# A change to a kernel

A Trainium2 kernel in raw Bass for eight cores. Each change is traced through the code before it is run; then its result is given, and at the end why.

## The inputs

From the reference program:

~~~python
D_MODEL = 1024
BATCH = 8
SEQ = 2048
DEPTH = 1
CHUNK = 64
Q_BLOCK = 128
HEAD_DIM = 64
N_HEADS_DIFF = D_MODEL // 256
DIFF_V_DIM = 2 * HEAD_DIM
N_HEADS_CHUNK = D_MODEL // 128
LEFT_CHUNKS = 8
BAND = (LEFT_CHUNKS + 1) * CHUNK
REL_CLIP = 128
N_MEM = 256
N_HEADS_MEM = 4
MEM_HEAD_DIM = D_MODEL // N_HEADS_MEM
D_FF = 4 * D_MODEL
ROPE_THETA = 10000.0
LN_EPS = 1e-5
NEG_INF = -1e30
DEEPNORM_ALPHA = (2.0 * DEPTH) ** 0.25
DEEPNORM_BETA = (8.0 * DEPTH) ** -0.25
W_DIFF_QK = N_HEADS_DIFF * 2 * HEAD_DIM
W_DIFF_V = N_HEADS_DIFF * DIFF_V_DIM
W_CHUNK = N_HEADS_CHUNK * HEAD_DIM
MIX_WIDTH = W_DIFF_V + W_CHUNK
IN_SPLITS = [W_DIFF_QK, W_DIFF_QK, W_DIFF_V, W_CHUNK, W_CHUNK, W_CHUNK]
IN_WIDTH = sum(IN_SPLITS)
def setup_inputs(seed: int = 0) -> dict:
    key = jax.random.key(seed)
    ks = jax.random.split(key, 24)
    f32 = jnp.float32
    beta = DEEPNORM_BETA
    x = jax.random.normal(ks[0], (BATCH, SEQ, D_MODEL), f32)
    mem = jax.random.normal(ks[1], (BATCH, N_MEM, D_MODEL), f32)
    start = jax.random.randint(ks[2], (BATCH, 1), 0, 64, dtype=jnp.int32) * CHUNK
    positions = (start + jnp.arange(SEQ, dtype=jnp.int32)[None, :]).astype(jnp.int32)
    col_scale = jnp.concatenate([
        jnp.ones((2 * W_DIFF_QK,), f32), jnp.full((W_DIFF_V,), beta, f32),
        jnp.ones((2 * W_CHUNK,), f32), jnp.full((W_CHUNK,), beta, f32)])
    w_in = jax.random.normal(ks[3], (DEPTH, D_MODEL, IN_WIDTH), f32) * (D_MODEL ** -0.5) * col_scale
    diff_lambda = jax.random.normal(ks[4], (DEPTH, 4, HEAD_DIM), f32) * 0.1
    subln_g = 1.0 + 0.02 * jax.random.normal(ks[5], (DEPTH, DIFF_V_DIM), f32)
    rel_bias = 0.2 * jax.random.normal(ks[6], (DEPTH, N_HEADS_CHUNK, 2 * REL_CLIP + 1), f32)
    w_o = jax.random.normal(ks[7], (DEPTH, MIX_WIDTH, D_MODEL), f32) * (MIX_WIDTH ** -0.5) * beta
    ln1_g = 1.0 + 0.02 * jax.random.normal(ks[8], (DEPTH, D_MODEL), f32)
    ln1_b = 0.02 * jax.random.normal(ks[9], (DEPTH, D_MODEL), f32)
    w_mq = jax.random.normal(ks[10], (DEPTH, D_MODEL, D_MODEL), f32) * (D_MODEL ** -0.5)
    w_mk = jax.random.normal(ks[11], (DEPTH, D_MODEL, D_MODEL), f32) * (D_MODEL ** -0.5)
    w_mv = jax.random.normal(ks[12], (DEPTH, D_MODEL, D_MODEL), f32) * (D_MODEL ** -0.5) * beta
    w_mo = jax.random.normal(ks[13], (DEPTH, D_MODEL, D_MODEL), f32) * (D_MODEL ** -0.5) * beta
    ln2_g = 1.0 + 0.02 * jax.random.normal(ks[14], (DEPTH, D_MODEL), f32)
    ln2_b = 0.02 * jax.random.normal(ks[15], (DEPTH, D_MODEL), f32)
    w_up = jax.random.normal(ks[16], (DEPTH, D_MODEL, D_FF), f32) * (D_MODEL ** -0.5) * beta
    w_down = jax.random.normal(ks[17], (DEPTH, D_FF, D_MODEL), f32) * (D_FF ** -0.5) * beta
    ln3_g = 1.0 + 0.02 * jax.random.normal(ks[18], (DEPTH, D_MODEL), f32)
    ln3_b = 0.02 * jax.random.normal(ks[19], (DEPTH, D_MODEL), f32)
    return {"x": x, "mem": mem, "positions": positions, "w_in": w_in,
            "diff_lambda": diff_lambda, "subln_g": subln_g, "rel_bias": rel_bias,
            "w_o": w_o, "ln1_g": ln1_g, "ln1_b": ln1_b,
            "w_mq": w_mq, "w_mk": w_mk, "w_mv": w_mv, "w_mo": w_mo,
            "ln2_g": ln2_g, "ln2_b": ln2_b, "w_up": w_up, "w_down": w_down,
            "ln3_g": ln3_g, "ln3_b": ln3_b}
~~~

## The kernel

This version passes the check below. Parts that the changes do not touch are left out, as marked.

~~~python
import math
from contextlib import ExitStack
import numpy as np
import ml_dtypes
import concourse.bass as bass
import concourse.mybir as mybir
from concourse.bass_utils import run_bass_kernel_spmd
F32 = mybir.dt.float32
BF16 = mybir.dt.bfloat16
I32 = mybir.dt.int32
AF = mybir.ActivationFunctionType
ALU = mybir.AluOpType
S_LEN = 2048
D = 1024
NT = 16
NG = 4
KC = 8
ALPHA = 2.0 ** 0.25
LAMBDA_INIT = 0.8 - 0.6 * math.exp(0.0)
LN_EPS = 1e-5
MASK_NEG = -1.0e4
CW1 = 6.28125
CW2 = 2.0 * math.pi - 6.28125
TWO_PI = 2.0 * math.pi
ARENA_BYTES = 210944
DIFF_UNITS = [(g, h, i) for g in range(8) for h in range(4) for i in range(g + 1)]
def chunk_kts(G):
    return list(range(max(0, 4 * G - 4), 4 * G + 4))
def chunk_geom(G, kt):
    q0 = G * 512
    return max(0, q0 - 128 * kt), min(640, q0 + 512 - 128 * kt)
def psum_plan():
    plan = {}
    used = [0] * 8
    turn = [0]
    def take(key, b=None):
        if b is None:
            b = turn[0] % 8
            turn[0] += 1
        used[b] += 1
        plan[key] = (b, used[b])
    for t in range(NT):
        take(("xtr", t))
        take(("va", t))
    for t in range(NT):
        take(("vb", t))
    for c in range(8, 16):
        for g in range(NG):
            take(("qk", c, g))
    for half in range(2):
        last = None
        for c in range(4 * half, 4 * half + 4):
            for g in range(NG):
                take(("qk", c, g))
                if last is not None:
                    take(("perm",) + last)
                last = (c, g)
        take(("perm",) + last)
    for n, (g, h, i) in enumerate(DIFF_UNITS):
        take(("ds", n), 2 * (n % 2))
        if i == g:
            take(("do", g, h), 4)
    for g in range(8):
        take(("dt", g), 6)
    n = 0
    for hp in range(4):
        for G in range(NG):
            for kt in chunk_kts(G):
                take(("cs", hp, G, kt), 2 + 2 * (n % 3))
                n += 1
            for i in range(2):
                take(("co", hp, G, i), i)
    turn[0] = 0
    def proj_ln(name):
        for j in range(2):
            for t in range(NT):
                take((name, j, t))
                if j == 1 and t >= 4:
                    take((name + "tr", t - 4))
        for t in range(NT - 4, NT):
            take((name + "tr", t))
    proj_ln("wo")
    for mt in range(2):
        take(("memtr", mt))
    for c in range(8):
        for g in range(NG):
            take(("qm", c, g))
    for c in range(8):
        take(("km", c))
    for j in range(2):
        for mt in range(2):
            take(("vm", j, mt))
    def cross_s(i):
        for mt in range(2):
            take(("xs", i, mt))
    cross_s(0)
    for i in range(16):
        if i < 15:
            cross_s(i + 1)
        take(("xz", i))
        for ec in range(2):
            take(("xo", i, ec))
    proj_ln("mo")
    def up(fg, g):
        for fc in range(4):
            take(("up", fg, fc, g))
    def down(fg, t):
        for half in range(2):
            take(("dn", fg, t, half))
    for fg in range(8):
        if fg < 7:
            for g in range(NG):
                up(fg, g)
            for t in range(NT):
                down(fg, t)
        else:
            up(fg, 0)
            for g in range(NG):
                if g + 1 < NG:
                    up(fg, g + 1)
                for t in range(4 * g, 4 * g + 4):
                    down(fg, t)
    return plan, used
def build_program():
    nc = bass.Bass("TRN2", target_bir_lowering=False)
    def din(name, shape, dt=F32):
        return nc.dram_tensor(name, list(shape), dt, kind="ExternalInput").ap()
    x_d = din("x", [S_LEN, D])
    mem_d = din("mem", [256, D])
    pos_d = din("posb", [128, S_LEN], I32)
    w_in_d = din("w_in", [D, 3072])
    w_o_d = din("w_o", [D, D])
    w_mq_d = din("w_mq", [D, D])
    w_mk_d = din("w_mk", [D, D])
    w_mv_d = din("w_mv", [D, D])
    w_mo_d = din("w_mo", [D, D])
    w_up_d = din("w_up", [D, 4096])
    w_dn_d = din("w_down", [4096, D])
    lam_d = din("lamb", [128, 256])
    subg_d = din("subg", [128, 128])
    bt_d = din("bt", [8, 128, 256])
    btc_d = din("btc", [128, 16])
    lnp_d = din("lnp", [3, 2, 128, D])
    cf_d = din("cf32", [128, 8])
    cb_d = din("cbf", [128, 256], BF16)
    out_d = nc.dram_tensor("out", [S_LEN, D], F32, kind="ExternalOutput").ap()
    plan, _ = psum_plan()
    with ExitStack() as st:
        AR = st.enter_context(nc.sbuf_tensor("arena", [128, ARENA_BYTES // 4], F32))
        PSALL = st.enter_context(nc.psum_tensor("psall", [128, 8 * 512], F32))
        PS = [PSALL[:, i * 512:(i + 1) * 512] for i in range(8)]
        def pspair(b0):
            return PSALL[:, b0 * 512:(b0 + 2) * 512].rearrange("p (t n) -> p t n", t=2)
        def sem(name):
            return st.enter_context(nc.semaphore(name))
        top = [0]
        def f32(n):
            a = (top[0] + 31) // 32 * 32
            top[0] = a + 4 * n
            assert top[0] <= ARENA_BYTES, top[0]
            return AR[:, a // 4:a // 4 + n]
        def bf16(n):
            return f32(n // 2).bitcast(BF16)
# ... lines 164 to 168 left out
        ACTT = actt_flat.rearrange("p (c t) -> p c t", c=KC)
# ... lines 170 to 179 left out
        QKT = bf16(16 * S_LEN).rearrange("p (c t) -> p c t", c=16)
        VA = bf16(NT * 4 * 130).rearrange("p (t h e) -> p t h e", t=NT, h=4)
        VB = bf16(NT * 8 * 128).rearrange("p (t h e) -> p t h e", t=NT, h=8)
# ... lines 183 to 191 left out
        BT = bt_flat.rearrange("p (h j) -> p h j", h=8)
# ... lines 193 to 207 left out
        X = f32(NT * D).rearrange("p (t n) -> p t n", t=NT)
        GB = f32(2 * D).rearrange("p (a n) -> p a n", a=2)
# ... lines 210 to 214 left out
        QMT = bf16(KC * S_LEN).rearrange("p (c t) -> p c t", c=KC)
        KMT = bf16(KC * 256).rearrange("p (c t) -> p c t", c=KC)
        MEMT = bf16(KC * 256).rearrange("p (c t) -> p c t", c=KC)
        VM = bf16(2 * D).rearrange("p (t n) -> p t n", t=2)
        MB = bf16(2 * D).rearrange("p (t n) -> p t n", t=2)
# ... lines 220 to 271 left out
        def wcols(k):
            return ring[k % 3].rearrange("p (k n) -> p k n", k=8)
        def wrows(k):
            return ring[k % 3].rearrange("p (k n) -> p k n", k=4)
        turn_of = {}
        n_turn = 80 + NT
        for key in ([("memtr", mt) for mt in range(2)] + [("qm", c, g) for c in range(8) for g in range(NG)]
                    + [("km", c) for c in range(8)] + [("vm", j, mt) for j in range(2) for mt in range(2)]):
            n_turn += 1
            turn_of[key] = "act" if n_turn % 2 else "dve"
        cross_groups = [(h, G) for h in range(4) for G in range(NG)]
        block = st.enter_context(nc.Block())
# ... lines 284 to 315 left out
        def _(e):
            def piece(k):
                if k >= 3:
                    b, u = plan[last_of[k - 3]]
                    e.wait_ge(full[b], u)
                kind, w_d, off = pieces[k]
                if kind == "c":
                    dst, src = wcols(k), w_d[:, off:off + 512]
                else:
                    dst, src = wrows(k), w_d[off:off + 512, :]
                e.dma_start(out=dst, in_=src.rearrange("(k p) n -> p k n", p=128)).then_inc(s_w[k % 3], 16)
            def beta(ln, t):
                if ln == 2 and t % 2 == 1:
                    e.wait_ge(s_nrm, 2 * NT + t + 1)
                    e.tensor_tensor(X[:, t, :], X[:, t, :], GB[:, 0, :], ALU.mult).then_inc(s_gamp, 1)
                    e.wait_ge(s_gamp, (t + 1) // 2)
                else:
                    e.wait_ge(s_gam, NT * ln + t + 1 if ln < 2 else 2 * NT + t // 2 + 1)
                if t == 0:
                    e.wait_ge(s_gb, 16 * (ln + 1))
                e.tensor_tensor(X[:, t, :], X[:, t, :], GB[:, 1, :], ALU.add).then_inc(s_aff, 1)
# ... lines 337 to 339 left out
                    e.wait_ge(full[b], u)
                e.dma_start(out=xb[t % 2], in_=x_d[t * 128:(t + 1) * 128, :]).then_inc(s_xb[t % 2], 16)
                if t == 0:
                    piece(0)
                if t == 2:
                    piece(1)
                    piece(2)
            for k in range(3, 10):
                piece(k)
            for t in range(NT):
                beta(0, t)
            e.dma_start(out=MB, in_=mem_d.rearrange("(t p) n -> p t n", p=128)).then_inc(s_mem, 16)
            for k in range(10, 18):
                piece(k)
            for t in range(NT):
                beta(1, t)
            for k in range(18, 32):
                piece(k)
            for t in range(NT):
                beta(2, t)
        @block.tensor
        def _(e):
            def bank(key):
                b, u = plan[key]
                if u > 1:
                    e.wait_ge(free[b], u - 1)
                return b
            def piece(k):
                e.wait_ge(s_w[k % 3], 16 * (k // 3 + 1))
            def gemm(key, lhs, rhs, cols, nk=KC):
                b = bank(key)
                for kc in range(nk):
                    i = e.matmul(PS[b][:, 0:cols], lhs(kc), rhs(kc), start=kc == 0, stop=kc == nk - 1)
                i.then_inc(full[b], 1)
            def feature_major(key, w, c, g):
                gemm(key, lambda kc: w[:, kc, c * 128:(c + 1) * 128],
                     lambda kc: ACTT[:, kc, g * 512:(g + 1) * 512], 512)
            def token_major(key, w, t):
                gemm(key, lambda kc: ACTT[:, kc, t * 128:(t + 1) * 128], lambda kc: w[:, kc, :], 512)
            def transposes(key, src):
                b = bank(key)
                pb = PS[b][:].bitcast(BF16)
                for c in range(KC):
                    i = e.transpose(pb[:, c * 128:(c + 1) * 128], src[:, c * 128:(c + 1) * 128], ident)
                i.then_inc(full[b], 1)
            e.wait_ge(s_cb, 16)
            for t in range(NT):
                e.wait_ge(s_xb[t % 2], 16 * (t // 2 + 1))
                transposes(("xtr", t), xb[t % 2])
                if t == 0:
                    piece(0)
                b, u = plan["xtr", t]
                e.wait_ge(free[b], u)
                token_major(("va", t), wcols(0), t)
            piece(1)
            for t in range(NT):
                token_major(("vb", t), wcols(1), t)
            for k in (2, 3):
                piece(k)
                for c in range(4):
                    for g in range(NG):
                        feature_major(("qk", 4 * k + c, g), wcols(k), c, g)
            def rotate(c, g):
                n = c * NG + g
                b2 = bank(("perm", c, g))
                e.wait_ge(s_q16, n + 1)
                e.matmul(PS[b2][:], perm, q16[n % 2], start=True, stop=True).then_inc(full[b2], 1)
            for half in range(2):
                piece(4 + half)
                for n in range(16):
                    c, g = 4 * half + n // NG, n % NG
                    feature_major(("qk", c, g), wcols(4 + half), c % 4, g)
                    if n:
                        rotate(4 * half + (n - 1) // NG, (n - 1) % NG)
                rotate(4 * half + 3, 3)
            e.wait_ge(s_rope, 32)
            e.wait_ge(s_ones, 3)
            def diff_scores(n):
                g, h, i = DIFF_UNITS[n]
                b = bank(("ds", n))
                for k in range(2):
                    kt = 2 * i + k
                    a = 128 if i == g and k == 1 else 0
                    for t in range(2):
                        rows = slice(t * 64, (t + 1) * 64)
                        m = e.matmul(PS[b + t][:, 256 * k:256 * k + 256 - a], QKT[rows, 4 + h, kt * 128:(kt + 1) * 128],
                                     QKT[rows, h, g * 256 + a:g * 256 + 256], start=True, stop=True)
                m.then_inc(full[b], 1)
            def diff_values(n):
                g, h, i = DIFF_UNITS[n]
                bo = bank(("do", g, h)) if i == 0 else 4
                b, u = plan["ds", n]
                e.wait_ge(free[b], u)
                if i == g:
                    e.wait_ge(s_msk, 4 * g + h + 1)
                for k in range(2):
                    for q in range(2):
                        if i == g and k > q:
                            continue
                        c = 256 * k + 128 * (q - k if i == g else q)
                        for t in range(2):
                            m = e.matmul(PS[bo + t][:, q * 129:(q + 1) * 129], ptp[n % 3][:, t, c:c + 128],
                                         VA[:, 2 * i + k, h, 0:129], start=i == 0 and k == 0 and q == 0, stop=False,
                                         skip_group_check=True)
                if i == g:
                    m.then_inc(full[bo], 1)
            def diff_back(g):
                b = bank(("dt", g))
                pb = PS[b][:].bitcast(BF16)
                e.wait_ge(s_y16, g + 1)
                for h in range(4):
                    for q in range(2):
                        m = e.transpose(pb[:, h * 256 + q * 128:h * 256 + q * 128 + 128], y16[g % 2][:, q, h, :], ident)
                m.then_inc(full[b], 1)
            for b in range(8):
                u = max([v[1] for k, v in plan.items() if v[0] == b and k[0] in ("qk", "perm", "vb")])
                e.wait_ge(free[b], u)
            diff_scores(0)
            for n, (g, h, i) in enumerate(DIFF_UNITS):
                if n + 1 < len(DIFF_UNITS):
                    diff_scores(n + 1)
                diff_values(n)
                if g and h == 2 and i == g:
                    diff_back(g - 1)
            diff_back(7)
            def chunk_scores(hp, G, kt):
                b = bank(("cs", hp, G, kt))
                j0, j1 = chunk_geom(G, kt)
                for i in range(2):
                    rows = slice(i * 64, i * 64 + 64)
                    m = e.matmul(PS[b + i][:, 0:j1 - j0], QKT[rows, 12 + hp, kt * 128:(kt + 1) * 128],
                                 QKT[rows, 8 + hp, 128 * kt + j0:128 * kt + j1], start=True, stop=True)
                m.then_inc(full[b], 1)
            def chunk_values(hp, G, kt, n, first, last):
                b, u = plan["cs", hp, G, kt]
                j0, j1 = chunk_geom(G, kt)
                c0 = 128 * kt + j0 - G * 512
                if first:
                    for i in range(2):
                        bank(("co", hp, G, i))
                e.wait_ge(free[b], u)
                for i in range(2):
                    h = 2 * hp + i
                    m = e.matmul(PS[i][:, c0:c0 + j1 - j0], VB[:, kt, h, :],
                                 ptp[n % 3][:, i, 0:j1 - j0], start=first, stop=False, skip_group_check=True)
                    if last:
                        m.then_inc(full[i], 1)
            for key in (("ds", 142), ("ds", 143), ("do", 7, 3), ("dt", 7)):
                b, u = plan[key]
                e.wait_ge(free[b], u)
            n = 0
            for hp in range(4):
                for G in range(NG):
                    kts = chunk_kts(G)
                    for kt in kts[:2]:
                        chunk_scores(hp, G, kt)
                    for i, kt in enumerate(kts):
                        if i + 2 < len(kts):
                            chunk_scores(hp, G, kts[i + 2])
                        chunk_values(hp, G, kt, n, i == 0, i == len(kts) - 1)
                        n += 1
            def proj_ln(name, k0):
                ln = ("wo", "mo").index(name)
                def back(t):
                    e.wait_ge(s_cast, NT * ln + t + 1)
                    transposes((name + "tr", t), xs16[t % 2])
                for j in range(2):
                    piece(k0 + j)
                    for t in range(NT):
                        token_major((name, j, t), wcols(k0 + j), t)
                        if j == 1 and t >= 4:
                            back(t - 4)
                for t in range(NT - 4, NT):
                    back(t)
            b, u = plan["co", 3, 3, 1]
            e.wait_ge(free[0], plan["co", 3, 3, 0][1])
            e.wait_ge(free[b], u)
            for b in range(2, 8, 2):
                u = max(v[1] for k, v in plan.items() if v[0] == b and k[0] in ("cs", "ds", "do", "dt"))
                e.wait_ge(free[b], u)
            proj_ln("wo", 6)
            e.wait_ge(s_mem, 16)
            for mt in range(2):
                transposes(("memtr", mt), MB[:, mt, :])
            for t in range(NT):
                b, u = plan["wotr", t]
                e.wait_ge(free[b], u)
            for j in range(2):
                piece(8 + j)
                for c in range(4):
                    for g in range(NG):
                        feature_major(("qm", 4 * j + c, g), wcols(8 + j), c, g)
            for mt in range(2):
                b, u = plan["memtr", mt]
                e.wait_ge(free[b], u)
            for j in range(2):
                w = wcols(10 + j)
                piece(10 + j)
                for c in range(4):
                    gemm(("km", 4 * j + c), lambda kc: w[:, kc, c * 128:(c + 1) * 128],
                         lambda kc: MEMT[:, kc, :], 256)
            for j in range(2):
                w = wcols(12 + j)
                piece(12 + j)
                for mt in range(2):
                    gemm(("vm", j, mt), lambda kc: MEMT[:, kc, mt * 128:(mt + 1) * 128],
                         lambda kc: w[:, kc, :], 512)
            for c in range(8):
                b, u = plan["qm", c, 3]
                e.wait_ge(free[b], u)
                b, u = plan["km", c]
                e.wait_ge(free[b], u)
            for j in range(2):
                for mt in range(2):
                    b, u = plan["vm", j, mt]
                    e.wait_ge(free[b], u)
            def cross_scores(i):
                h, G = cross_groups[i]
                for mt in range(2):
                    gemm(("xs", i, mt), lambda dc: KMT[:, 2 * h + dc, mt * 128:(mt + 1) * 128],
                         lambda dc: QMT[:, 2 * h + dc, G * 512:(G + 1) * 512], 512, 2)
            def cross_values(i):
                h, G = cross_groups[i]
                for mt in range(2):
                    b, u = plan["xs", i, mt]
                    e.wait_ge(free[b], u)
                gemm(("xz", i), lambda mt: ones_bf, lambda mt: ptm[(2 * i + mt) % 4], 512, 2)
                for ec in range(2):
                    gemm(("xo", i, ec), lambda mt: VM[:, mt, h * 256 + ec * 128:h * 256 + (ec + 1) * 128],
                         lambda mt: ptm[(2 * i + mt) % 4], 512, 2)
            cross_scores(0)
            for i in range(16):
                if i < 15:
                    cross_scores(i + 1)
                cross_values(i)
            for i in range(16):
                for ec in range(2):
                    b, u = plan["xo", i, ec]
# ... lines 578 to 582 left out
            def up(fg, g):
                for fc in range(4):
                    feature_major(("up", fg, fc, g), wcols(16 + 2 * fg), fc, g)
            def down(fg, t):
                e.wait_ge(s_sq, 16 * fg + 4 * (t // 4) + 4)
                w = wrows(17 + 2 * fg)
                for half in range(2):
                    gemm(("dn", fg, t, half), lambda fc: hts[fg % 2][:, fc, t * 128:(t + 1) * 128],
                         lambda fc: w[:, fc, half * 512:(half + 1) * 512], 512, 4)
            for fg in range(8):
                piece(16 + 2 * fg)
                if fg < 7:
# ... lines 595 to 597 left out
                    for t in range(NT):
                        down(fg, t)
                else:
                    up(fg, 0)
                    piece(17 + 2 * fg)
# ... lines 603 to 608 left out
        def _(e):
            order = [0]
            def step(i):
                i.then_inc(s_ac, 1)
                order[0] += 1
            def from_bank(key):
                b, u = plan[key]
                e.wait_ge(full[b], u)
                return b
            def evac(key, dst, src=lambda b: PS[b][:]):
                b = from_bank(key)
                e.copy(dst, src(b)).then_inc(free[b], 1)
            def evac_t(key, dst):
                b = from_bank(key)
                e.copy(dst, PS[b][:].bitcast(BF16).rearrange("p (c t) -> p c t", c=KC)).then_inc(free[b], 1)
            for t in range(NT):
# ... lines 625 to 642 left out
            def diff_exp(n):
                g, h, i = DIFF_UNITS[n]
                b = from_bank(("ds", n))
                w = 384 if i == g else 512
                e.activation(ptp[n % 3][:, :, 0:w], pspair(b)[:, :, 0:w], AF.Exp, scale=0.125).then_inc(free[b], 1)
            def diff_rstd(g):
                e.wait_ge(s_ss, g + 1)
                step(e.activation(rsd[g % 2], ssd[g % 2], AF.Ln, scale=1.0 / 128.0, bias=epsc))
                e.wait_ge(s_ac, order[0])
                e.activation(rsd[g % 2], rsd[g % 2], AF.Exp, scale=-0.5).then_inc(s_rs, 1)
            e.wait_ge(s_cf, 16)
            for n, (g, h, i) in enumerate(DIFF_UNITS):
                if g and h == 1 and i == 0:
                    diff_rstd(g - 1)
                diff_exp(n)
            diff_rstd(7)
            b, u = plan["dt", 7]
            e.wait_ge(free[b], u)
            n = 0
            nb = 0
            g = 0
            for hp in range(4):
                for G in range(NG):
                    for kt in chunk_kts(G):
# ... lines 667 to 669 left out
                        if j0 < 256:
                            nb += 1
                            e.wait_ge(s_bias, nb)
                        i = e.activation(ptp[n % 3][:, :, 0:w_plain], pspair(b)[:, :, 0:w_plain], AF.Exp, scale=0.125)
                        if w_plain < w_all:
                            i = e.activation(ptp[n % 3][:, :, w_plain:w_all], pspair(b)[:, :, w_plain:w_all], AF.Exp,
                                             scale=0.125, bias=maskb2)
                        i.then_inc(free[b], 1)
# ... lines 678 to 685 left out
            def ln_scale(ln, t):
                k = t % 3 if ln == 0 else (NT * ln + t) % 3
                mv = stats_t[:, k * 20 + 12:k * 20 + 14]
                rstd = stats_t[:, k * 20 + 14:k * 20 + 15]
# ... lines 690 to 699 left out
            def ln_cast(ln, t):
                e.wait_ge(s_aff, NT * ln + t + 1)
                if t >= 2:
                    b, u = plan[("wotr", "motr")[ln], t - 2]
                    e.wait_ge(full[b], u)
                e.copy(xs16[t % 2], X[:, t, :]).then_inc(s_cast, 1)
            def ln_back(ln, t):
                evac_t((("wotr", "motr")[ln], t), ACTT[:, :, t * 128:(t + 1) * 128])
            def norm(ln):
                for t in range(NT + 4):
                    if t >= 4:
                        ln_back(ln, t - 4)
                    if 3 <= t < NT + 3:
                        ln_cast(ln, t - 3)
                    if 1 <= t < NT + 1:
                        ln_scale(ln, t - 1)
            norm(0)
            def shared(key, dst, cols=512):
                if turn_of[key] == "act":
                    evac(key, dst, lambda b: PS[b][:, 0:cols])
            for mt in range(2):
                if turn_of["memtr", mt] == "act":
# ... lines 722 to 730 left out
            def cross_exp(i):
                for mt in range(2):
                    b = from_bank(("xs", i, mt))
                    if i >= 2:
                        bo, u = plan["xo", i - 2, 1]
                        e.wait_ge(full[bo], u)
                    e.activation(ptm[(2 * i + mt) % 4], PS[b][:], AF.Exp, scale=1.0 / 16.0).then_inc(free[b], 1)
            cross_exp(0)
            for i in range(16):
# ... lines 740 to 742 left out
                if i >= 2:
                    bo, u = plan["xo", i - 2, 1]
                    e.wait_ge(free[bo], u)
                e.activation(rzm[i % 2], PS[b][:], AF.Ln).then_inc(free[b], 1)
                e.wait_ge(free[b], plan["xz", i][1])
# ... lines 748 to 750 left out
            def relu(fg, g, n):
                for fc in range(4):
                    b = from_bank(("up", fg, fc, g))
                    if n >= 3:
                        e.wait_ge(s_sq, n - 2)
                    e.activation(rl[n % 3], PS[b][:], AF.Relu).then_inc(free[b], 1)
                    n += 1
                return n
            for fg in range(8):
                if fg < 7:
                    for g in range(NG):
                        n = relu(fg, g, n)
                else:
                    n = relu(fg, 0, n)
                    for g in range(NG):
# ... lines 766 to 771 left out
        @block.vector
        def _(e):
            order = [0]
            def step(i):
                i.then_inc(s_dv, 1)
                order[0] += 1
            def ordered():
                e.wait_ge(s_dv, order[0])
            def from_bank(key):
                b, u = plan[key]
                e.wait_ge(full[b], u)
                return b
            e.memset(ones_bf, 1.0).then_inc(s_ones, 1)
            e.memset(VA[:, :, :, 128:129], 1.0).then_inc(s_ones, 1)
            e.memset(VB[:, :, :, 64:128], 1.0).then_inc(s_ones, 1)
            pf, kf, ki = scr[0], scr[2], scr[3].bitcast(I32)
            e.wait_ge(s_cf, 16)
            for g in range(NG):
                cs = slice(g * 512, (g + 1) * 512)
                e.wait_ge(s_pos, 16 * (g + 1))
                if g:
                    e.wait_ge(s_tab, g)
                e.tensor_copy(pf, posi).then_inc(s_posu, 1)
                e.wait_ge(s_posu, g + 1)
                step(e.tensor_scalar(kf, pf, invf_lo, None, ALU.mult))
                ordered()
                step(e.scalar_tensor_tensor(pf, pf, invf, kf, ALU.mult, ALU.add))
                for which, tab in ((0, sin_t), (1, cos_t)):
                    ang = tab[:, cs]
                    ordered()
                    step(e.tensor_scalar(ang, pf, 0.0 if which == 0 else math.pi / 2, None, ALU.add))
                    ordered()
                    step(e.tensor_scalar(kf, ang, 1.0 / TWO_PI, None, ALU.mult))
                    ordered()
                    step(e.tensor_copy(ki, kf))
                    ordered()
                    step(e.tensor_copy(kf, ki))
                    ordered()
                    step(e.scalar_tensor_tensor(ang, kf, -CW1, ang, ALU.mult, ALU.add))
                    ordered()
                    step(e.scalar_tensor_tensor(ang, kf, -CW2, ang, ALU.mult, ALU.add))
                    ordered()
                    step(e.tensor_scalar(kf, ang, math.pi, -TWO_PI, ALU.is_gt, ALU.mult))
                    ordered()
                    step(e.tensor_tensor(ang, ang, kf, ALU.add))
                    ordered()
                    step(e.tensor_scalar(kf, ang, -math.pi, TWO_PI, ALU.is_lt, ALU.mult))
                    ordered()
                    i = e.tensor_tensor(ang, ang, kf, ALU.add)
                    if which == 0:
                        step(i)
                    else:
                        i.then_inc(s_tab, 1)
            e.wait_ge(s_sin, 2)
            step(e.tensor_scalar(sin_t, sin_t, sgn, None, ALU.mult))
            ordered()
            for n in range(32):
                c, g = n // NG, n % NG
                cs = slice(g * 512, (g + 1) * 512)
                b = from_bank(("qk", c, g))
                if n:
                    e.wait_ge(s_rope, n)
                else:
                    e.wait_ge(s_tab, NG)
                e.wait_ge(s_q16, n + 1)
                e.tensor_tensor(scr[0], PS[b][:], cos_t[:, cs], ALU.mult).then_inc(free[b], 1)
                b2 = from_bank(("perm", c, g))
                e.tensor_tensor(scr[1], PS[b2][:], sin_t[:, cs], ALU.mult).then_inc(free[b2], 1)
                e.wait_ge(free[b2], plan["perm", c, g][1])
                e.tensor_tensor(QKT[:, c, cs], scr[0], scr[1], ALU.add).then_inc(s_rope, 1)
            e.wait_ge(s_btin, 16)
            e.wait_ge(s_btcin, 16)
            for h in range(8):
                step(e.tensor_scalar(BT[:, h, :], BT[:, h, :], btc_all[:, h:h + 1], None, ALU.subtract))
            ordered()
            e.tensor_scalar(bt_flat, bt_flat, 8.0, None, ALU.mult).then_inc(s_bt, 1)
            e.wait_ge(s_lamin, 16)
            lp2 = lp.rearrange("p (a d) -> p a d", a=2)
            l4 = lamt.rearrange("p (a d) -> p a d", a=4)
            neglam, e1, e2 = smallf[:, 0:1], smallf[:, 1:2], smallf[:, 2:3]
            step(e.tensor_tensor(lp2[:, 0, :], l4[:, 0, :], l4[:, 1, :], ALU.mult))
            step(e.tensor_tensor(lp2[:, 1, :], l4[:, 2, :], l4[:, 3, :], ALU.mult))
            ordered()
            e.reduce_sum(e1, lp2[:, 0, :], mybir.AxisListType.X).then_inc(s_le, 1)
            e.reduce_sum(e2, lp2[:, 1, :], mybir.AxisListType.X).then_inc(s_le, 1)
            e.wait_ge(s_lx, 2)
            step(e.scalar_tensor_tensor(neglam, e2, -LAMBDA_INIT, e1, ALU.add, ALU.subtract))
            e.wait_ge(s_gin, 16)
            step(e.tensor_scalar(gbc, gbc, 1.0 - LAMBDA_INIT, None, ALU.mult))
            ordered()
            ov = pspair(4)
            rz = rzd[:, 0:4].rearrange("p (t q) -> p t q", t=2)
            rzn = rzd[:, 4:6]
            def diff_mask(n):
                b, u = plan["ds", n]
                e.wait_ge(free[b], u)
                p32 = ptp[n % 3][64:128, :, :].bitcast(F32).rearrange("p t (k n) -> p t k n", k=2)
                e.memset(p32[:, :, :, 0:32], 0.0).then_inc(s_msk, 1)
            def diff_combine(g, h):
                b = from_bank(("do", g, h))
                y = yb[g % 2]
                ordered()
                step(e.reciprocal(rz, ov[:, :, 0:258].rearrange("p t (q e) -> p t q e", q=2)[:, :, :, 128]))
                ordered()
                step(e.tensor_scalar(rzn, rz[:, 1, :], neglam, None, ALU.mult))
                for q in range(2):
                    step(e.tensor_scalar(y[:, q, h, :], ov[:, 0, q * 129:q * 129 + 128], rz[:, 0, q:q + 1], None, ALU.mult))
                ordered()
                for q in range(2):
                    m = e.scalar_tensor_tensor(y[:, q, h, :], ov[:, 1, q * 129:q * 129 + 128], rzn[:, q:q + 1],
                                               y[:, q, h, :], ALU.mult, ALU.add)
                    if q == 0:
                        step(m)
                m.then_inc(free[b], 1)
            def diff_sums(g):
                b, u = plan["do", g, 3]
                e.wait_ge(free[b], u)
                yf = yb[g % 2].rearrange("p q h e -> p (q h e)")
                step(e.tensor_tensor(ysq, yf, yf, ALU.mult))
                ordered()
                e.reduce_sum(ssd[g % 2], ysq.rearrange("p (x e) -> p x e", x=8), mybir.AxisListType.X).then_inc(s_ss, 1)
            def diff_norm(g):
                e.wait_ge(s_rs, g + 1)
                if g >= 2:
                    b, u = plan["dt", g - 2]
                    e.wait_ge(full[b], u)
                for q in range(2):
                    for h in range(4):
                        m = e.scalar_tensor_tensor(y16[g % 2][:, q, h, :], yb[g % 2][:, q, h, :],
                                                   rsd[g % 2][:, 4 * q + h:4 * q + h + 1], gbc, ALU.mult, ALU.mult)
                        if q + h < 4:
                            step(m)
                m.then_inc(s_y16, 1)
                e.wait_ge(s_y16, g + 1)
            def diff_place(g):
                b = from_bank(("dt", g))
                e.tensor_copy(ACTT[:, 0:4, g * 256:(g + 1) * 256],
                              PS[b][:].bitcast(BF16).rearrange("p (h t) -> p h t", h=4)).then_inc(free[b], 1)
            for n, (g, h, i) in enumerate(DIFF_UNITS):
                if i < g:
                    continue
                diff_mask(n)
                diff_combine(g, h)
                if g and h == 1:
                    diff_norm(g - 1)
                if h == 3:
                    if g:
                        diff_place(g - 1)
                    diff_sums(g)
            diff_norm(7)
            diff_place(7)
            e.wait_ge(s_bt, 1)
            g = 0
            for hp in range(4):
                for G in range(NG):
                    for kt in chunk_kts(G):
                        j0, j1 = chunk_geom(G, kt)
                        wa = max(0, min(j1, 256) - j0)
                        if wa:
                            b = from_bank(("cs", hp, G, kt))
                            pp = pspair(b)[:, :, 0:wa]
                            e.tensor_tensor(pp, pp, BT[:, 2 * hp:2 * hp + 2, j0:j0 + wa], ALU.add).then_inc(s_bias, 1)
                    for i in range(2):
                        rows = slice(i * 64, i * 64 + 64)
                        from_bank(("co", hp, G, i))
                        e.wait_ge(s_crz, 2 * g + i + 1)
                        e.tensor_tensor(ACTT[rows, 4 + hp, G * 512:(G + 1) * 512], PS[i][0:64, :],
                                        fs[2 * (g % 2) + i][0:64, :], ALU.mult).then_inc(free[i], 1)
                    g += 1
            def ln_stats(ln, t):
                k = t % 3 if ln == 0 else (NT * ln + t) % 3
                st6 = stats_t[:, k * 20:k * 20 + 12].rearrange("p (a b) -> p a b", a=2)
                mv = stats_t[:, k * 20 + 12:k * 20 + 14]
                negmean = stats_t[:, k * 20 + 15:k * 20 + 16]
                if NT * ln + t >= 3:
                    e.wait_ge(s_nrm, NT * ln + t - 2)
                step(e.bn_stats(st6[:, 0, :], X[:, t, 0:512]))
                step(e.bn_stats(st6[:, 1, :], X[:, t, 512:1024]))
                ordered()
                step(e.bn_aggr(mv, st6))
                ordered()
                e.tensor_scalar(negmean, mv[:, 0:1], -1.0, None, ALU.mult).then_inc(s_mv, 1)
            def ln_gamma(ln, t):
                e.wait_ge(s_nrm, NT * ln + t + 1)
                if t == 0:
                    e.wait_ge(s_gb, 16 * (ln + 1))
                e.tensor_tensor(X[:, t, :], X[:, t, :], GB[:, 0, :], ALU.mult).then_inc(s_gam, 1)
            def proj_ln(ln, name):
                for j in range(2):
                    for t in range(NT):
                        n = j * NT + t
                        b = from_bank((name, j, t))
                        dst = X[:, t, j * 512:(j + 1) * 512]
                        if ln == 0:
                            e.wait_ge(s_xin[n % 3], 16 * (n // 3 + 1))
                            e.scalar_tensor_tensor(dst, xin[n % 3], ALPHA, PS[b][:], ALU.mult, ALU.add).then_inc(free[b], 1)
                        else:
                            e.scalar_tensor_tensor(dst, dst, ALPHA, PS[b][:], ALU.mult, ALU.add).then_inc(free[b], 1)
                        if j == 1:
                            e.wait_ge(free[b], plan[name, 1, t][1])
                            ln_stats(ln, t)
                            if t >= 2:
                                ln_gamma(ln, t - 2)
                for t in (NT - 2, NT - 1):
                    ln_gamma(ln, t)
            proj_ln(0, "wo")
            def shared(key, dst, cols=512):
                if turn_of[key] == "dve":
                    b = from_bank(key)
                    e.tensor_copy(dst, PS[b][:, 0:cols]).then_inc(free[b], 1)
            for mt in range(2):
                if turn_of["memtr", mt] == "dve":
                    b = from_bank(("memtr", mt))
                    e.tensor_copy(MEMT[:, :, mt * 128:(mt + 1) * 128],
                                  PS[b][:].bitcast(BF16).rearrange("p (c t) -> p c t", c=KC)).then_inc(free[b], 1)
            for c in range(8):
                for g in range(NG):
                    shared(("qm", c, g), QMT[:, c, g * 512:(g + 1) * 512])
            for c in range(8):
                shared(("km", c), KMT[:, c, :], 256)
            for j in range(2):
                for mt in range(2):
                    shared(("vm", j, mt), VM[:, mt, j * 512:(j + 1) * 512])
            for i, (h, G) in enumerate(cross_groups):
                e.wait_ge(s_rzm, i + 1)
                for ec in range(2):
                    b = from_bank(("xo", i, ec))
                    e.tensor_tensor(ACTT[:, 2 * h + ec, G * 512:(G + 1) * 512], PS[b][:], rzm[i % 2],
                                    ALU.mult).then_inc(free[b], 1)
            proj_ln(1, "mo")
            def square(fg, g, n):
                for fc in range(4):
                    b, u = plan["up", fg, fc, g]
                    e.wait_ge(free[b], u)
                    if n >= 32 and g == 0 and fc == 0:
                        b, u = plan["dn", fg - 2, 15, 1]
                        e.wait_ge(full[b], u)
                    e.tensor_tensor(hts[fg % 2][:, fc, g * 512:(g + 1) * 512], rl[n % 3], rl[n % 3],
                                    ALU.mult).then_inc(s_sq, 1)
                    n += 1
                return n
            def accumulate(fg, t):
                for half in range(2):
                    b = from_bank(("dn", fg, t, half))
                    dst = X[:, t, half * 512:(half + 1) * 512]
                    if fg == 0:
                        if half == 0:
                            e.wait_ge(s_aff, NT + t + 1)
                        e.scalar_tensor_tensor(dst, dst, ALPHA, PS[b][:], ALU.mult, ALU.add).then_inc(free[b], 1)
                    else:
                        bp, u = plan["dn", fg - 1, t, half]
                        e.wait_ge(free[bp], u)
                        e.tensor_tensor(dst, dst, PS[b][:], ALU.add).then_inc(free[b], 1)
            def ln_gamma_even(t):
                if t % 2 == 0:
                    e.wait_ge(s_nrm, 2 * NT + t + 1)
                    e.wait_ge(s_gb, 48)
                    e.tensor_tensor(X[:, t, :], X[:, t, :], GB[:, 0, :], ALU.mult).then_inc(s_gam, 1)
            n = 0
            for fg in range(8):
                if fg < 7:
                    for g in range(NG):
                        n = square(fg, g, n)
                    for t in range(NT):
                        accumulate(fg, t)
                else:
                    n = square(fg, 0, n)
                    for g in range(NG):
# ... lines 1040 to 1106 left out
_CACHE = {}
def kernel(**inputs):
    in_maps = _prep(**inputs)
    if "nc" not in _CACHE:
        _CACHE["nc"] = build_program()
    res = run_bass_kernel_spmd(_CACHE["nc"], in_maps, core_ids=list(range(8)))
    return np.stack([r["out"] for r in res.results], axis=0).astype(np.float32)
~~~

## The check

Each version is built for the chip and then run in the instruction-level simulator with its race detector on. The run must end, and the outputs must be finite and agree with the reference within bounds. A version can fail by a data race, a semaphore race, a deadlock, NaN or inf, wrong values, a read of memory that it has not written, or a refusal by the build. The simulator fills memory that was never written with NaN and refuses most reads of bytes that still belong to an earlier tile.

## Change 1, to the kernel above

~~~diff
--- before.py
+++ after.py
@@ -59,9 +59,10 @@
     for n, (g, h, i) in enumerate(DIFF_UNITS):
         take(("ds", n), 2 * (n % 2))
         if i == g:
-            take(("do", g, h), 4)
-    for g in range(8):
-        take(("dt", g), 6)
+            take(("do", g, h), 4 + 2 * (h % 2))
+            if g and h == 2:
+                take(("dt", g - 1), 6)
+    take(("dt", 7), 6)
     n = 0
     for hp in range(4):
         for G in range(NG):
@@ -427,7 +428,7 @@
                 m.then_inc(full[b], 1)
             def diff_values(n):
                 g, h, i = DIFF_UNITS[n]
-                bo = bank(("do", g, h)) if i == 0 else 4
+                bo = bank(("do", g, h)) if i == 0 else 4 + 2 * (h % 2)
                 b, u = plan["ds", n]
                 e.wait_ge(free[b], u)
                 if i == g:
@@ -484,7 +485,7 @@
                                  ptp[n % 3][:, i, 0:j1 - j0], start=first, stop=False, skip_group_check=True)
                     if last:
                         m.then_inc(full[i], 1)
-            for key in (("ds", 142), ("ds", 143), ("do", 7, 3), ("dt", 7)):
+            for key in (("ds", 142), ("ds", 143), ("do", 7, 2), ("do", 7, 3), ("dt", 7)):
                 b, u = plan[key]
                 e.wait_ge(free[b], u)
             n = 0
@@ -859,7 +860,7 @@
             e.wait_ge(s_gin, 16)
             step(e.tensor_scalar(gbc, gbc, 1.0 - LAMBDA_INIT, None, ALU.mult))
             ordered()
-            ov = pspair(4)
+            ov2 = [pspair(4), pspair(6)]
             rz = rzd[:, 0:4].rearrange("p (t q) -> p t q", t=2)
             rzn = rzd[:, 4:6]
             def diff_mask(n):
@@ -869,6 +870,7 @@
                 e.memset(p32[:, :, :, 0:32], 0.0).then_inc(s_msk, 1)
             def diff_combine(g, h):
                 b = from_bank(("do", g, h))
+                ov = ov2[h % 2]
                 y = yb[g % 2]
                 ordered()
                 step(e.reciprocal(rz, ov[:, :, 0:258].rearrange("p t (q e) -> p t q e", q=2)[:, :, :, 128]))
@@ -910,13 +912,13 @@
             for n, (g, h, i) in enumerate(DIFF_UNITS):
                 if i < g:
                     continue
+                if g and h == 3:
+                    diff_place(g - 1)
                 diff_mask(n)
                 diff_combine(g, h)
                 if g and h == 1:
                     diff_norm(g - 1)
                 if h == 3:
-                    if g:
-                        diff_place(g - 1)
                     diff_sums(g)
             diff_norm(7)
             diff_place(7)
~~~

### Trace

1. Hunks in order.
 - `psum_plan`: `("do", g, h)` moves from bank 4 to bank 4 or 6 by head parity. `("dt", g-1)` is now counted on bank 6 between heads 2 and 3 of group g, and `("dt", 7)` last.
 - `diff_values`: `bo` for i > 0 follows the same parity, so output matmuls reach banks 4/5 or 6/7.
 - PE's wait list before the chunk part gains `("do", 7, 2)`.
 - Vector: `ov` becomes `ov2 = [pspair(4), pspair(6)]`, chosen by `h % 2` in `diff_combine`.
 - Vector loop: `diff_place(g - 1)` moves from after `diff_combine(g, 3)` to before `diff_mask` of head 3.

2. Does the plan's count on bank 6 match the order in which PE fills it? By the plan, g=0 gives do(0,1), do(0,3). g=1 gives do(1,1), dt(0), do(1,3). g=7 gives do(7,1), dt(6), do(7,3), and dt(7) follows. On PE, `bank(("do", g, h))` comes at i == 0 and the increment at i == g. `diff_back(g - 1)` runs after `diff_values` of (g, 2, g), before values of (g, 3, 0). The end has `diff_back(7)`. The lists agree. Bank 4 gets do(g,0), do(g,2) in the same order on both sides. Both plan and PE put `i == g` once per head, so no use is counted twice.

3. Does the vector engine free bank 6 in that order? For g=1 it runs combine(1,0) on 4, combine(1,1) on 6, norm(0), combine(1,2) on 4, place(0) on 6, mask, combine(1,3) on 6. That is do(1,1), dt(0), do(1,3). Had place stayed after combine(1,3), the order would have been wrong; the moved lines correct it. At g=7 the tail is combine(7,3), sums, norm(7), place(7), matching dt(7) last. In this phase only PE increments `full[4]`, `full[6]`, and only Vector increments `free[4]`, `free[6]`, so no other engine's increment can meet a wait.

4. Can the chain stall? Take g=1.
 - PE `diff_back(0)` waits `free[6]` for do(1,1), given by combine(1,1), and `s_y16` >= 1, given by norm(0). Both precede mask(1,2) on Vector.
 - norm(0) waits `s_rs` >= 1 from Scalar's `diff_rstd(0)`, placed before the exp of unit (1,1,0), and that waits `s_ss` >= 1 from sums(0), after combine(0,3). Combine(0,3) needs only units of g=0, all earlier in Scalar's queue.
 - place(0) waits `full[6]` for dt(0). PE reaches it after values (1,2,1), which needs mask(1,2), already issued before combine(1,2).
 - PE values (1,3,0) wait `free[6]` for dt(0), given by place(0); nothing before place(0) on Vector needs do(1,3).
 The middle groups repeat this. At the end dt(7) needs do(7,3) freed and `s_y16` = 8 from norm(7), whose `s_rs` = 8 comes from `diff_rstd(7)` after sums(7). No cycle exists.

5. Are banks 6 and 7 clear before do(0,1)? Before the diff part PE loops `for b in range(8)` and waits the last `qk`, `perm` and `vb` use of every bank, bank 7 included. Later, bank 7 is written by do(g,1) and do(g,3) only, guarded by semaphore 6: do(1,3) waits dt(0), freed by Vector after combine(1,1) and so after the reads of bank 7. In-order Vector completion is what makes one increment cover both banks; the skill's PSUM page calls the VectorE queue strict FIFO, and the last `scalar_tensor_tensor` carries the increment.

6. Accumulation bits after a transpose in bank 6. do(g,3) starts with `start=i == 0 and k == 0 and q == 0` for each t on bank 6 + t. The Trainium skill's PSUM page says the first matmul clears the bits of the whole 2 KiB bank, so columns 129 to 257 are overwritten by the first q = 1 matmul and then accumulate. The heads now overlapping lie in different banks, so neither start clears the other's bits. The transposes fill 4 × 256 = 1024 bf16 elements, exactly one bank, and bank 7 is not touched.

7. A quieter loss: formerly combine of the next head waited `full[4]`, which PE gave only after the previous head's `free[4]`. Now consecutive heads use different banks, so that wait is gone. The previous head's last `scalar_tensor_tensor` increments only `free[b]`, not `s_dv`, and it reads `rzn[:, 1:2]`. Can the next head overwrite `rzn` too early?
 The next combine does `ordered()`, then `step(e.reciprocal(rz, ...))`, `ordered()`, then the write to `rzn`. The reciprocal sits behind that last instruction in the strict FIFO, so the second `ordered()`, which waits for the reciprocal's completion, is met only after it finished. `rz` itself is read by the counted `tensor_scalar` steps, all covered by the first `ordered()`. The previous last instruction does not read `rz`.

8. `diff_sums(g)` reads all heads of `yb`, waiting only for do(g,3) on bank 6. Does it see head 2's last write, counted on `free[4]`? That write precedes combine(g,3)'s last instruction on the same queue, and several completion waits lie between (the `ordered()` calls after reciprocal). It is landed. Different heads write disjoint columns of `yb`.

9. `ysq`: sums(g) overwrites what the reduce of sums(g-1) read. norm(g-1) waits `s_rs`, which Scalar gives after `s_ss`, so this stays ordered. `ssd` and `rsd` alternate, with the same chain.
 `y16[g % 2]` is rewritten after `full` of dt(g-2), looked up in the new plan. norm(2), run in g=3, waits dt(0) and finds it long done.

10. PE can now start head h+1 before combine h. Does that overrun `ptp`? Exp of n+3 waits scores n+3, which PE issues after values n+1, hence after values n, which waited for `s_msk`. Mask order is unchanged, so 4g + h + 1 still names the right memset. The move of place delays head 3's mask and combine, and step 4 shows place needs nothing behind it.

11. Bank conflicts: while Vector reads 4/5, PE may write 6/7 and scores in 0 to 3; Scalar reads 0 to 3. While place reads bank 6, PE is held at values (g,3,0) and only writes score banks. None share a bank.

12. Passing on to the chunk part: `cs` uses pairs 2, 4, 6. The list now waits do(7,2) for bank 4, do(7,3) and dt(7) for bank 6, and both last `ds`. Scalar waits dt(7) by its key. `turn[0]` is not advanced by explicit banks, so later rotation is unchanged. Parts of Scalar's chunk code are left out, but they take plan keys.

13. Operands: `pspair(6)` has the same shape and type as `pspair(4)`, columns 3072 to 4095, inside the 4096. Every PSUM read keeps one PSUM input per instruction.

14. Weighing: counts, order, waits and start flags agree. The riskiest new access is the `rzn` overwrite by the next head, closed by `ordered()` after the reciprocal, together with FIFO completion. The remaining doubt is a detector that takes a stricter view of same-engine order than that. The forecast is a pass.

Verdict before the run: it passes the check (chance of passing: 90 in 100).

### Result

The version passed the check. It also gave the right result on a Trainium2 chip.

## Why change 1 passed

A near version deadlocked:

~~~text
DeadlockException: Deadlock detected!
simulate(): machine quiescent with 5 timeline(s) still parked — deadlock:
  Core 0: PE waits for DVE, DVE waits for PE.
  Core 0: PE is stuck at I-1671 (EventSemaphore, just before kernel.py:442): diff_masked (Sem139) is 6 and must be >= 7. DVE I-11327 (Memset, kernel.py:870) would add 1, but comes 21 instructions after I-11306, where DVE is stuck; 25 more instructions would add to it.
  Core 0: DVE is stuck at I-11306 (EventSemaphore, just before kernel.py:876): full6 (Sem106) is 20 and must be >= 21. PE I-1687 (Matmult, kernel.py:453) would add 1, but comes 16 instructions after I-1671, where PE is stuck; 119 more instructions would add to it.
[cut]
~~~

From that version to this one:

~~~diff
--- before.py
+++ after.py
@@ -429,5 +429,5 @@
             def diff_values(n):
                 g, h, i = DIFF_UNITS[n]
-                bo = bank(("do", g, h)) if i == 0 else 4
+                bo = bank(("do", g, h)) if i == 0 else 4 + 2 * (h % 2)
                 b, u = plan["ds", n]
                 e.wait_ge(free[b], u)
~~~

The fragile place is `bo` in `diff_values`. For `i == 0` it comes from the plan, but for later key blocks the line recomputes the bank, and it names both where the matmuls write and which semaphore `m.then_inc(full[bo], 1)` raises. It must agree with `take(("do", g, h), 4 + 2 * (h % 2))`. The line `else 4 + 2 * (h % 2)` keeps it so.

The near version kept `else 4`. Group 0 has only `i == 0`, so it survived. Before the diff part 144 plan uses give 18 per bank. do(0,1) and do(0,3) bring `full[6]` to 20, and do(1,1) should make it 21. Its last matmul is in unit (1,1,1), where `else 4` sends the increment to `full[4]`.

The message shows the rest. DVE is stuck with full6 at 20, needing 21: that is `from_bank` in `diff_combine(1, 1)`. PE is stuck at diff_masked 6, needing 7, which is 4·1 + 2 + 1, unit (1,2,1). That memset, I-11327, lies behind DVE's wait at I-11306. The next increment of full6, I-1687, likely the last transpose of `diff_back(0)`, lies behind PE's wait at I-1671.

The rule comes from the code and the message: the bank of an increment must be the bank the reader's plan key names. The near version on a chip: not run.

The trace in hindsight. The forecast was right. Steps 2 to 4 decided it, with matching counts on both engines, but step 2 never followed `bo` to `full[bo]` for i > 0, the line the near run proves decisive.

Step 5: "In-order Vector completion is what makes one increment cover both banks". Bank 4 or 6 is covered by `ordered()` before the last two reads; queue order is needed only for the q = 0 read of bank 5 or 7.

Step 10: "values n, which waited for `s_msk`". That wait stands under `if i == g`, so 32 of the 144 units have it.

The result settles step 14's doubt about a stricter detector for this version. Step 12 says of Scalar's left-out chunk lines that "they take plan keys". The printed code does not show those lines, so this was an assumption, and the pass is only consistent with it.

To carry over. When a planned PSUM bank starts to depend on an index, check every place that recomputes the bank instead of reading the plan, above all one that also picks the semaphore, and run the first trip on which the recomputed bank differs from the old one (here group 1, head 1; head 0 takes the same branch, but its bank is 4 either way).
